# A change to a kernel

A Trainium2 kernel in raw Bass. Each change is traced through the code before it is run; then its result is given, and at the end why.

## The inputs

From the reference program:

~~~python
D_MODEL = 1024
BATCH = 1
SEQ = 256
DEPTH = 1
GRID_W = 64
CTX_LEN = 256
N_BRANCH = 3
D_BR = D_MODEL // 2
HY_ORDER = 2
HY_BANDS = 16
HY_POS_DIM = 1 + 2 * HY_BANDS
HY_FILTER_HID = 64
HY_DECAY_SLOW = 3.07
HY_DECAY_FAST = 15.35
FN_GROUPS = 4
FN_GROUP_W = D_BR // FN_GROUPS
ML_HEADS = 4
ML_HD = D_BR // ML_HEADS
ML_CHUNK = 128
ML_FGATE_LO = 3.0
ML_FGATE_HI = 6.0
P_HY = 3 * D_BR
P_FN = D_BR
P_ML = 4 * D_BR
P_MLG = 4 * ML_HEADS
P_GATE = N_BRANCH * D_MODEL
OFF_FN = P_HY
OFF_ML = OFF_FN + P_FN
OFF_MLG = OFF_ML + P_ML
OFF_GATE = OFF_MLG + P_MLG
P_TOT = OFF_GATE + P_GATE
MOE_GROUPS = 4
MOE_PER_GROUP = 4
MOE_EXPERTS = MOE_GROUPS * MOE_PER_GROUP
MOE_TOPK = 2
EXPERT_HID = D_MODEL // 4
EPS = 1e-6
DEPTH_2 = 2
HEAD_DIM = 64
D_MIX = D_MODEL
A_HEADS = (3 * D_MIX) // (8 * HEAD_DIM)
A_WIDTH = A_HEADS * HEAD_DIM
IDX_HEADS = 4
IDX_DIM = HEAD_DIM
DSA_TOPK_MAX = 256
B_HEADS = D_MIX // (4 * HEAD_DIM)
B_QK_DIM = HEAD_DIM // 2
B_WIDTH = B_HEADS * HEAD_DIM
def setup_inputs(seed=0):
    out = dict(first_inputs(seed))
    for name, value in second_inputs(seed + 1).items():
        if name != "x":
            out[name + "_2"] = value
    return out
def setup_inputs(seed=0):
    import zlib
    import numpy as np
    out = dict(_drawn_inputs(seed))
    spreads = {}
    factors = {'norm1_w': 3.059,
     'norm2_w': 5.322,
     'hy_f_freq': 3.845,
     'ml_conv_b': 8.0,
     'ml_norm_w': 5.69,
     'moe_rg_b': 8.0,
     'moe_re_b': 8.0,
     'diff_lambda_2': 3.7,
     'diff_subln_2': 8.0,
     'g_attn_2': 6.464,
     'g_ffn_2': 5.451,
     'g_final_2': 5.578}
    for name, (base, spread) in spreads.items():
        noise = np.random.default_rng([zlib.crc32(name.encode()), seed]).standard_normal(out[name].shape)
        drawn = base * np.exp(spread * noise) if base else spread * noise
        out[name] = __import__('jax').numpy.asarray(drawn.astype(out[name].dtype))
    for name, factor in factors.items():
        out[name] = (out[name] * factor).astype(out[name].dtype)
    return out
~~~

## The kernel

This version passes the check below. Parts that the changes do not touch are left out, as marked.

~~~python
import math
from contextlib import ExitStack
import concourse.bass as bass
import numpy as np
from concourse import mybir
F32 = mybir.dt.float32
I32 = mybir.dt.int32
ALU = mybir.AluOpType
ACT = mybir.ActivationFunctionType
AX = mybir.AxisListType
P = 128
T = 256
NT = T // P
D = 1024
KD = D // P
DBR = D // 2
# ... lines 17 to 27 left out
A_H, B_H, C_H, HD = 6, 4, 6, 64
O_QA, O_KA, O_VA, O_QI, O_KI, O_WI = 0, 384, 448, 512, 768, 832
O_QB, O_KB, O_VB, O_QC, O_KC, O_VC, D_IN = 836, 1092, 1348, 1604, 1988, 2372, 2756
# ... lines 31 to 37 left out
NS = 3
SLOT = 6144
# ... lines 40 to 66 left out
    for name, src, at, n in COLS:
# ... lines 68 to 91 left out
def shape_constants():
# ... lines 93 to 96 left out
    def rows(a):
# ... lines 98 to 134 left out
PASSES = ("q", "k", "kc", "v", "vc", "o", "vh", "x1", "x2", "fn")
# ... lines 136 to 138 left out
MERGE_ORDER = (2, 1, 0)
QUAD = 4608
def unit_order():
    loads, releases = ADA_UNITS[0:4], ADA_UNITS[0:4]
    for p, name in enumerate(PASSES):
        a, b = ADA_UNITS[4 + 2 * p:6 + 2 * p]
        unit = ("in1", IN1_UNIT[name])
# ... lines 146 to 152 left out
def half_done(sem, p, half):
    name = PASSES[p]
    if half and name not in ("k", "v"):
        return sem("units_used"), USED["in1"][IN1_UNIT[name]]
    return sem("half_mm"), sum(1 + (PASSES[i] in ("k", "v")) for i in range(p)) + 1 + half
NCELL, CELL = 9, NS * SLOT // 9
CAP, NB = 96, 3
# ... lines 160 to 163 left out
def unit_plan():
    plan, n, wide = {}, 0, 0
    used, full, cfull = [0] * NCELL, [0] * NS, [0] * NCELL
    order = {unit: i + 1 for i, unit in enumerate(RELEASES)}
    at, quads = [0] * (NS * SLOT // 512), [0] * 4
# ... lines 169 to 182 left out
    used = [max(at[4 * c:4 * c + 4]) for c in range(NCELL)]
    def narrow(cell):
        nonlocal n
        entry = (cell, used[cell], cfull[cell] + 1, n + 1)
        n += 1
        used[cell], cfull[cell] = n, cfull[cell] + 1
        return entry
    for name, count, body in STAGES:
        if body:
            steps = moe_steps(name)
            first, at, gu, dn = 3 * (wide % NS), 0, [], []
            for s in range(len(steps) + 1):
                if name == "moe2" and s and (s - 1) % 3 == 0:
                    first, at = (first + KD) % NCELL if s == 1 else first, 0
# ... lines 197 to 206 left out
        for _ in range(count):
# ... lines 208 to 210 left out
            used[3 * s:3 * s + 3], full[s] = [n] * 3, full[s] + 1
        plan[name] = (plan.get(name, ((),))[0] + tuple(entries),)
    return plan
PLAN = unit_plan()
USED = {}
for _i, (_n, _j) in enumerate(RELEASES):
    USED.setdefault(_n, {})[_j] = _i + 1
_at = len(RELEASES)
for _n, _k, _body in STAGES:
    for _i in range(_k):
# ... lines 221 to 239 stand in the diff
LAM_INIT = [0.8 - 0.6 * math.exp(-0.3 * l) for l in range(2)]
def build(nc, A, blob_in, out):
    with ExitStack() as ctx:
        def sb(name, shape, dt=F32):
            return ctx.enter_context(nc.sbuf_tensor(name, shape, dt))
        sems = {}
        def sem(name):
            if name not in sems:
                sems[name] = ctx.enter_context(nc.semaphore(name))
            return sems[name]
# ... lines 250 to 254 left out
        hT = sb("hT", [P, KD, T])
        late = sb("late", [P, 2 * D])
        grow = sb("grow", [P, 2, D])
        arena = sb("arena", [P, ARENA])
        rowv = sb("rowv", [P, 2 * DBR])
# ... lines 260 to 287 left out
        cosn = sb("cosn", [P, NT, 12])
        sinn = sb("sinn", [P, NT, 12])
        amx = sb("amx", [P, 2, 4])
        asum = sb("asum", [P, 2, 4])
        ars = sb("ars", [P, 2, 8])
        top = sb("top", [P, 8])
        wix = sb("wix", [P, NT, 4])
        ps = ctx.enter_context(nc.psum_tensor("ps", [P, 8, 512], F32))
        def const(name, n=P):
            o, w = CONST[name]
            return blob[0:n, o:o + w]
        def const2(name):
            return const(name).rearrange("p (b n) -> p b n", b=NT)
        def region(off, *shape):
            n = int(np.prod(shape))
            v = arena[:, off:off + n]
            if len(shape) == 1:
                return v
            names = "abcd"[:len(shape)]
            return v.rearrange(f"p ({' '.join(names)}) -> p {' '.join(names)}", **dict(zip(names, shape)))
        def col(name, k, n=1):
            return colv[:, COL[name] + k:COL[name] + k + n]
        ident = const("ident")
# ... lines 311 to 330 left out
        hTc = late[:, :].rearrange("p (k n) -> p k n", k=KD)
        all_ps = ps[:, :, :].rearrange("p b n -> p (b n)")
# ... lines 333 to 335 left out
        cell_full = [sem(f"cell{c}_full") for c in range(NCELL)]
        cells = ring[:, :, :].rearrange("p s n -> p (s n)").rearrange("p (c n) -> p c n", c=NCELL)
        DMA2 = 32
        used = sem("units_used")
# ... lines 340 to 345 stand in the diff
        def sq(b, o, ri):
            at_ = R_SQ + o * 2048 + b * 1024 + ri * DBR
            return arena[:, at_:at_ + DBR]
        rows_of = {name: nc.dram_tensor(f"rows_{name}", ((MOE_JOBS[name] - 1) * CAP, D), F32).ap() for name in MOE_JOBS}
# ... lines 350 to 352 left out
        def _(sp):
            def enter(entry):
                s, free, _ = entry
                if free:
                    sp.wait_ge(used, free)
                return s
            def columns(s, src, width, of=ring, ready=full):
                dst = of[:, s, 0:KD * width].rearrange("p (k n) -> p k n", k=KD)
                for a, b in ((0, 3), (3, 6), (6, 8)):
                    sp.dma_start(dst[:, a:b, :], src[a * P:b * P, :].rearrange("(k p) n -> p k n", p=P)).then_inc(ready[s], 16)
# ... lines 363 to 390 left out
            def gate_and_branch(s, j):
                k, half = MERGE_ORDER[j // 2], j % 2
                src = A["w_in"][0, :, GATE0 + (2 * k + half) * 512:GATE0 + (2 * k + half + 1) * 512]
                dst = ring[:, s, 0:4096].rearrange("p (k n) -> p k n", k=KD)
# ... lines 395 to 402 left out
            done = {}
            g1, u1, d1 = A["moe_w_gate"][0], A["moe_w_up"][0], A["moe_w_down"][0]
            g2, u2, d2 = A["w_exp_gate_2"][0], A["w_exp_up_2"][0], A["w_exp_down_2"][0]
            def gate_up_cell(name, step, k):
                job, c, width = moe_steps(name)[step]
                cell, free, _, _ = PLAN[name][0][step][k]
                sp.wait_ge(used, free)
                rows, base = slice(k * P, (k + 1) * P), 1024 * c
                for i, (w1, w2) in enumerate(((g1, g2), (u1, u2))):
                    dst = cells[:, cell, i * width:(i + 1) * width]
                    if name == "moe1":
                        sp.dma_start(dst.rearrange("p (e n) -> p e n", e=4),
                                     w1[4 * job:4 * job + 4, rows, :].rearrange("e p n -> p e n")).then_inc(cell_full[cell], 16)
                    else:
                        sp.dma_start(dst, w2[job, rows, base:base + width]).then_inc(cell_full[cell], 16)
            def down_cell(name, step, m):
                job, c, width = moe_steps(name)[step]
                cell, free, _, _ = PLAN[name][1][step][m]
                sp.wait_ge(used, free)
                dst = cells[:, cell, :].rearrange("p (r n) -> p r n", r=2)
# ... lines 423 to 449 left out
        def _(pool):
# ... lines 451 to 473 left out
            for i, name in enumerate(("moe1", "moe2")):
# ... lines 475 to 478 left out
                with pool.Else():
                    pool.wait_ge(sem(f"{name}_index"), 1)
                    pool.wait_ge(sem(f"{name}_stored"), 16 * (MOE_JOBS[name] - 1))
                    for t_ in range(picked[name]):
                        for b in range(NT):
                            dst = region((R_YA, R_YB)[t_], NT, D)[:, b, :]
# ... lines 485 to 489 left out
        def _(pe):
            mm = nc.tensor.matmul
            def unit(entry):
                s, _, n = entry
                pe.wait_ge(full[s], DMA3 * n)
                return s
            def w512(s, k, a=0, n=512, width=512):
                return ring[:, s, k * width + a:k * width + a + n]
# ... lines 498 to 505 left out
            def gate_rows(a):
                pe.wait_ge(sem("diag"), a + 1)
                for g in range(16):
                    last = mm(ps[:, 4 + g // 4, (g % 4) * P:(g % 4 + 1) * P], const("ones"), xn[:, g * P:(g + 1) * P],
                              start=True, stop=True)
                last.then_inc(sem("gaterow_mm"), 1)
# ... lines 512 to 575 left out
            def hT_part(name, k):
                if k % 2 == 0:
                    pe.wait_ge(sem("hT_low" if k < KD // 2 else "hT_high"), 2 * TRS.index(name) + 1 + (k % 4) // 2)
            def rows_by(s, src, bank, n=512, name=None):
                for b in range(NT):
                    for k in range(KD):
                        if b == 0 and name:
                            hT_part(name, k)
                        last = mm(ps[:, bank + b, 0:n], src[:, k, b * P:(b + 1) * P], w512(s, k, 0, n, n),
                                  start=k == 0, stop=k == KD - 1)
                return last
# ... lines 587 to 911 left out
            def moe_mm(name, i):
# ... lines 913 to 965 left out
                def spread(p):
                    b, half = divmod(p, 2)
                    mm(ps[:, p, :], selT[:, b * P:(b + 1) * P], ye[:, half * 512:(half + 1) * 512],
                       start=True, stop=True).then_inc(sem(f"{name}_spread"), 1)
                def small():
                    gather(0, 3)
                    gathered = 1
                    for s in range(len(steps) + 1):
# ... lines 974 to 987 left out
                        if s:
                            pj, pc, pw = steps[s - 1]
                            if pc == 0 and pj:
                                pe.wait_ge(sem(f"{name}_ye"), 2 * pj)
# ... lines 992 to 1045 left out
            def router(name, i):
                for r in range(2):
                    pe.wait_ge(sem("hT_high" if r else "hT_low"), 2 * TRS.index(name) + 2)
# ... lines 1049 to 1052 left out
                for b in range(NT):
                    last = mm(ps[:, 3, T + 32 * b:T + 32 * b + 20], scores_of[:, b * P:(b + 1) * P], const("strips")[:, 0:20],
                              start=True, stop=True)
                last.then_inc(sem("router_mm"), 1)
            pe.wait_ge(sem("merged"), 12)
            out_proj("out1", macc)
            turn("x2")
            router("x2", 0)
# ... lines 1061 to 1144 stand in the diff
                        last = nc.tensor.transpose(ps[:, 4 + k // 2, (k % 2) * T + b * P:(k % 2) * T + (b + 1) * P],
                                                   xn2[:, b, k * P:(k + 1) * P], ident)
                last.then_inc(sem("y_t"), 1)
                pe.wait_ge(sem("yT"), l + 1)
                out_proj(f"out2_{l}", hT)
                turn(f"f{l}")
                if l == 0:
                    for c, entry in enumerate(PLAN["ff"][0]):
# ... lines 1153 to 1159 left out
        def _(act):
            ac = nc.scalar.activation
            def sqrt_of(i, width, src, dst):
                act.wait_ge(sem("ms"), i)
                ac(dst, src, ACT.Sqrt).then_inc(sem("std"), 1)
# ... lines 1165 to 1177 left out
            act.dma_start(colv[:, :], A["columns"][:, :]).then_inc(sem("cols_in"), 16)
            act.dma_start(blob[:, 0:NEARLY], blob_in[:, 0:NEARLY]).then_inc(sem("ident_in"), 16)
            act.dma_start(h_flat[0:64, 0:NFILT], A["filter"][:, :]).then_inc(sem("filter_in"), 16)
            act.dma_start(x[:, :, :], A["x"][0].rearrange("(b p) d -> p b d", p=P)).then_inc(sem("x_in"), 16)
            act.dma_start(fw3, A["hy_f_w3"][0]).then_inc(sem("w3_in"), 16)
            act.dma_start(late[:, :].rearrange("p (b d) -> p b d", b=NT),
                          A["ctx"][0].rearrange("(b p) d -> p b d", p=P)).then_inc(sem("ctx_in"), 16)
            act.dma_start(blob[:, NEARLY:NFILTER], blob_in[:, NEARLY:NFILTER]).then_inc(sem("spectra_tables_in"), 16)
            def turned(n, dst, gain, shift, bank=4):
                act.wait_ge(sem("turned"), 2 * n)
                for k in range(KD // 2, KD):
                    last = ac(dst[:, k, :], ps[:, bank + k // 2, (k % 2) * T:(k % 2 + 1) * T], ACT.Identity,
                              bias=shift[:, k:k + 1], scale=gain[:, k:k + 1])
                    if k % 2:
                        last.then_inc(sem("hT_high"), 1)
            def strip_in(i):
# ... lines 1194 to 1196 left out
                ac(quads[:, s, 4096:4608], ps[:, 2, :], ACT.Copy).then_inc(sem("strip_in"), 1)
# ... lines 1198 to 1214 left out
            for b in range(NT):
                ac(region(R_EXP + 2048 * b, 2048), region(R_DEC, 2048), ACT.Exp, scale=const("tneg")[:, b:b + 1]).then_inc(sem("decay"), 1)
# ... lines 1217 to 1222 left out
            def z_in(name, half):
                p = PASSES.index(name)
                act.wait_ge(*half_done(sem, p, half))
                dst, b0 = targets[name]
# ... lines 1227 to 1293 left out
            def gate_sigmoid(n):
                k, half = MERGE_ORDER[n // 4], (n // 2) % 2
# ... lines 1296 to 1298 left out
                for i in range(2):
                    last = ac(sgm[:, n % 2, i, :], ps[:, 2 * (n % 2), i * T:(i + 1) * T], ACT.Sigmoid,
                              bias=col("bg", k * 8 + half * 4 + 2 * (n % 2) + i))
# ... lines 1302 to 1329 left out
            def moe_silu(name, i):
# ... lines 1331 to 1333 left out
                units = sum(len(x) for x in gu + dn) // jobs
                final = len(MOE_WIDTHS[name]) - 1
                he, sg, ye = region(R_HE, 2, KD, CAP), region(R_MG, 8, T), region(R_YE, D)
                def he_in(j, x0):
                    act.wait_ge(sem(f"{name}_gathered"), j + 1)
                    for k in range(KD // 2, KD):
                        last = ac(he[:, j % 2, k, :], ps[:, x0 + k // 4, (k % 4) * CAP:(k % 4 + 1) * CAP], ACT.Identity,
                                  bias=mod[:, 24 + k:25 + k], scale=ga[:, 8 + k:9 + k])
                    last.then_inc(sem(f"{name}_he"), 1)
                def small():
                    he_in(0, 3)
                    for s in range(len(steps) + 1):
                        a0, x0 = 3 * (s % 2), 3 * ((s + 1) % 2)
                        if s < len(steps):
# ... lines 1348 to 1350 left out
                            act.wait_ge(used, gu[s][-1][3])
# ... lines 1352 to 1355 left out
                        if s and steps[s - 1][1] == final:
                            j = steps[s - 1][0]
                            act.wait_ge(used, dn[s - 1][-1][3])
# ... lines 1359 to 1367 left out
                def large_silu(rounds, s):
                    act.wait_ge(used, rounds * units + gu[s][-1][3])
# ... lines 1370 to 1373 left out
                def large_rows(rounds, s):
                    act.wait_ge(used, rounds * units + dn[s][-1][3])
# ... lines 1376 to 1397 left out
            def router_in(i):
                act.wait_ge(sem("router_mm"), 2 * i + 1)
                ac(scores_of, ps[:, 3, 0:T], ACT.Copy).then_inc(sem("router_rows"), 1)
            act.wait_ge(sem("consts_in"), 16)
            block_stds(0)
            turned(3, hT, ga[:, 8:16], mod[:, 24:32])
            router_in(0)
            act.wait_ge(sem("rt_max"), 1)
            for b in range(NT):
                ac(rt[:, b, 24:28], rt[:, b, 0:4], ACT.Exp, bias=rt[:, b, 28:29], accum_out=rt[:, b, 29:30])
            ac(rt[:, :, 31:32], rt[:, :, 30:31], ACT.Exp).then_inc(sem("rt_exp"), 1)
            moe_silu("moe1", 0)
# ... lines 1410 to 1426 stand in the diff
                        act.wait_ge(sem("ix_used"), NT * l + qb)
# ... lines 1428 to 1455 stand in the diff
                block_stds(2 + 2 * l)
                turned(5 + 2 * l, hT, ga[:, 8:16], mod[:, 24:32])
                if l == 0:
# ... lines 1459 to 1463 left out
            ac(rt[:, :, 31:32], rt[:, :, 30:31], ACT.Exp).then_inc(sem("rt_exp"), 1)
# ... lines 1465 to 1467 left out
        def _(dve):
            v = nc.vector
            fence = dve.drain
            def bc(ap, *shape):
                return ap.to_broadcast(list(shape))
# ... lines 1473 to 1484 left out
            def ada_sum(a, u):
                s, _, n = PLAN[f"ada{a}"][0][u]
# ... lines 1487 to 1497 left out
            def mod_in(a, u0, u1, bank):
                dve.wait_ge(used, USED[f"ada{a}"][u1 - 1])
                v.tensor_copy(modn[:, 4 * u0:4 * u1], ps[:, bank, 4 * u0:4 * u1]).then_inc(sem("mod_in"), 1)
            v.memset(cstrip[:, :, :], 0.0).then_inc(sem("cstrip_zero"), 1)
            v.memset(dn[:, :], 0.0).then_inc(sem("act_ready"), 2)
            def rstd(i, src):
# ... lines 1504 to 1506 left out
                v.tensor_scalar(st[:, 0:2], st[:, 0:2], 1.0 / D, EPS, ALU.mult, ALU.add).then_inc(sem("ms"), 1)
# ... lines 1508 to 1545 left out
            for i, (b, o) in enumerate((b, o) for b in range(NT) for o in range(2)):
                bank = (0, 4, 6, 0)[i]
# ... lines 1548 to 1816 left out
            v.tensor_copy(grow[:, :, :].rearrange("p a n -> p (a n)"), all_ps[:, 2048:4096]).then_inc(sem("gaterow_in"), 1)
# ... lines 1818 to 1842 left out
            def gate_rows(a):
                for g in range(16):
                    c = 16 + g if g < 8 else 32 + g
                    last = v.tensor_scalar(xn[:, g * P:(g + 1) * P], ident, mod[:, c:c + 1], None, ALU.mult)
                last.then_inc(sem("diag"), 1)
                dve.wait_ge(sem("gaterow_mm"), a + 1)
                v.tensor_copy(grow[:, :, :].rearrange("p a n -> p (a n)"), all_ps[:, 2048:4096]).then_inc(sem("gaterow_in"), 1)
                fence()
# ... lines 1851 to 1941 left out
            def moe_act(name, i, between):
# ... lines 1943 to 1981 left out
                def index():
                    if name == "moe1":
                        hot = [msk[:, :, 0:jobs]]
                    else:
                        hot = [rt[:, :, 48:48 + jobs], rt[:, :, 56:56 + jobs]]
                    v.tensor_scalar(w_all[:, 0, 0:jobs], iota[:, 0:jobs], float(CAP), -float(CAP) - 1.0, ALU.mult, ALU.add)
                    fence()
                    v.tensor_tensor(pos[:, :, 0:jobs - 1], slots[:, :, 0:jobs - 1],
                                    bc(w_all[:, 0, 0:jobs - 1].unsqueeze(1), P, NT, jobs - 1), ALU.add)
                    fence()
                    for t_, h in enumerate(hot):
                        for b in range(NT):
                            v.tensor_tensor_reduce(w_all[:, 1, 0:jobs - 1], h[:, b, 0:jobs - 1], pos[:, b, 0:jobs - 1], 1.0, 0.0,
                                                   ALU.mult, ALU.add, rowx[:, 2 * t_ + b:2 * t_ + b + 1])
                            v.tensor_scalar(roww[:, 2 * t_ + b:2 * t_ + b + 1], h[:, b, jobs - 1:jobs], -1.0, 1.0, ALU.mult, ALU.add)
                            fence()
                            if name == "moe2":
                                v.tensor_tensor(roww[:, 2 * t_ + b:2 * t_ + b + 1], roww[:, 2 * t_ + b:2 * t_ + b + 1],
                                                rt[:, b, 35 + t_:36 + t_], ALU.mult)
                    n = NT * len(hot)
                    v.tensor_copy(rowi[:, 0:n], rowx[:, 0:n]).then_inc(sem(f"{name}_index"), 1)
                    fence()
# ... lines 2004 to 2079 left out
                def large():
# ... lines 2081 to 2099 left out
                    for b in range(NT):
                        add_gated(b, 0, D, ya[:, b, :], 1).then_inc(sem("block_in"), 1)
# ... lines 2102 to 2134 left out
                v.reciprocal(st[:, 12 + b:13 + b], st[:, 10 + b:11 + b])
                fence()
                v.tensor_scalar(xn2[:, b, :], x[:, b, :], st[:, 12 + b:13 + b], None, ALU.mult).then_inc(sem("normed"), 1)
            for l in range(2):
# ... lines 2139 to 2173 stand in the diff
                buf = (region(R_SM + 4 * T, 2, T), region(R_IX, 2, T))
                sc = [[buf[qb][:, i, 0:(qb + 1) * P] for i in range(2)] for qb in range(NT)]
                tops = (top[:, :], rt[:, 0, 0:8])
                for qb in range(NT):
                    ns = (qb + 1) * P
                    dve.wait_ge(sem("ix_in"), NT * l + qb + 1)
                    v.tensor_scalar(sc[qb][0], rel[:, 0, 0:ns], wix[:, qb, 0:1], None, ALU.mult)
# ... lines 2181 to 2195 left out
                for qb in range(NT):
                    v.tensor_scalar(sc[qb][1], sc[qb][0], TAKEN / 1.5, MASKED, ALU.is_gt, ALU.mult)
                fence()
                for qb in range(NT):
# ... lines 2200 to 2205 stand in the diff
                    ns = (qb + 1) * P
                    dve.wait_ge(sem("s_mm"), len(JOBS) * l + j + 1)
                    if j >= 2:
# ... lines 2209 to 2215 stand in the diff
                                           ).then_inc(sem("masked"), 1)
                    fence()
                    v.tensor_reduce(amx[:, j % 2, 0:n], sm[:, j % 2, 0:n, 0:ns], AX.X, ALU.max)
                    fence()
                    v.tensor_scalar(amx[:, j % 2, 0:n], amx[:, j % 2, 0:n], -1.0, None, ALU.mult).then_inc(sem("row_max"), 1)
                def probs(j):
                    br, h0, n, qb = JOBS[j]
                    ns = (qb + 1) * P
                    fence()
                    dve.wait_ge(sem("exped"), len(JOBS) * l + j + 1)
                    last = v.reciprocal(ars[:, j % 2, 0:n], asum[:, j % 2, 0:n])
                    if br == "B":
                        fence()
                        for i in range(0, n, 2):
                            v.tensor_scalar(sm[:, j % 2, i + 1, 0:ns], sm[:, j % 2, i + 1, 0:ns], ars[:, j % 2, i + 1:i + 2],
                                            lamt[:, 4 + l:5 + l], ALU.mult, ALU.mult)
                        fence()
# ... lines 2233 to 2246 stand in the diff
                        last = v.tensor_tensor(dst, src, bc(ars[:, j % 2, 0:n].unsqueeze(2), P, n, HD), ALU.mult)
                    else:
                        last = v.tensor_tensor(dst.rearrange("p (a b) n -> p b a n", a=2), src.rearrange("p (b a) n -> p b a n", b=2),
                                               bc(ars[:, j % 2, 0:4].rearrange("p (b a) -> p b a", b=2).unsqueeze(3), P, 2, 2, HD),
# ... lines 2251 to 2259 stand in the diff
                outputs_in(len(JOBS) - 1)
                fence()
                yb = xn2[:, :, A_H * HD:(A_H + B_H) * HD]
                sq2 = region(R_SM, NT, B_H * HD)
                v.tensor_tensor(sq2, yb, yb, ALU.mult)
                fence()
                v.tensor_reduce(st[:, 0:8], region(R_SM, 8, HD), AX.X, ALU.add)
                fence()
                v.tensor_scalar(st[:, 0:8], st[:, 0:8], 1.0 / HD, SUB_EPS, ALU.mult, ALU.add).then_inc(sem("ms"), 1)
# ... lines 2269 to 2284 left out
                if l == 0:
# ... lines 2286 to 2295 left out
                    add_gated(0, 0, D, all_ps[:, 2048:2048 + D], 1).then_inc(sem("block_in"), 1)
                    dve.wait_ge(used, USED["ff"][NCH - 1])
                    add_gated(1, 0, D, all_ps[:, 2048 + D:4096], 1).then_inc(sem("block_in"), 1)
# ... lines 2299 to 2328 left out
~~~

## The check

Each version is built for the chip and then run in the instruction-level simulator with its race detector on. The run must end, and the outputs must be finite and agree with the reference within bounds. A version can fail by a data race, a semaphore race, a deadlock, NaN or inf, wrong values, a read of memory that it has not written, or a refusal by the build. The simulator fills memory that was never written with NaN and refuses most reads of bytes that still belong to an earlier tile.

## Change 1, to the kernel above

~~~diff
--- before.py
+++ after.py
@@ -221,19 +221,25 @@
         USED.setdefault(_n, {})[len(USED[_n])] = _at + _i + 1
     _at += _k
 IN1_COLS = (ML0, ML0 + DBR, ML0 + 2 * DBR, ML0 + 3 * DBR, 0, DBR, 2 * DBR, 3 * DBR)
-IN2_COLS = tuple((c, min(512, D_IN - c)) for c in range(0, D_IN, 512))
+IN2_COLS = tuple((c, min(512, D_IN - c)) for c in (512, 1024, 1536, 0, 2048, 2560))
 ZQ, ZK, ZFN = 12, 16, 20
 R_Z, R_KF, R_KC, R_V1, R_OG, R_VT, ARENA = 0, 6144, 10240, 11264, 13328, 14352, 15376
 R_EXP, R_SQ, R_H3, R_DEC, R_FT, R_LAM = 6144, 6144, 10240, 3072, 14336, 15104
 R_PQ = {(0, 0): 0, (1, 0): 1024, (0, 1): 2048, (1, 1): 5120}
-R_PJ, R_FM, R_SM, R_PT, R_IX, R_SEL = 0, 5512, 10376, 12424, 13448, 13960
+R_PJ, R_FM, R_SM, R_PT, R_IX, R_SEL, R_ROT = 0, 5512, 10376, 12424, 13448, 13960, 14480
 R_SG, R_AT = 0, 512
 R_MG, R_MA, R_MT, R_YA, R_HE, R_SE, R_ST, R_YE, R_IOTA, R_MW, R_YB, R_ROW = 0, 2048, 4096, 6144, 8192, 9728, 9920, 10944, 11968, 12096, 12288, 14400
 FM_COLS = (0, 128, 256, 384, 320, 512, 640, 768, 704, 836, 964, 1092, 1220, 1604, 1732, 1860, 1988, 2116, 2244)
 FM_QA, FM_KA, FM_QI, FM_KI, FM_QB, FM_KB, FM_QC, FM_KC = 0, (3, 4), 5, (7, 8), 9, 11, 13, 16
 NFM = len(FM_COLS)
-JOBS = [(br, h0, n, qb) for br, h0, n in (("B", 0, 4), ("B", 4, 4), ("C", 0, 4), ("C", 4, 2), ("A", 0, 4), ("A", 4, 2))
+TURNS = {"index": (5, 9), "B": (9, 13), "A": (0, 4), "A_last": (4, 5), "C0": (13, 15), "C1": (15, 17), "C2": (17, 19)}
+TURN_BANK = {"index": 4, "B": 4, "A": 6, "A_last": 7, "C0": 2, "C1": 2, "C2": 2}
+def turned_count(l, name):
+    return len(TURNS) * l + list(TURNS).index(name) + 1
+JOBS = [(br, h0, n, qb) for br, h0, n in (("B", 0, 4), ("B", 4, 4), ("A", 0, 4), ("A", 4, 2), ("C", 0, 4), ("C", 4, 2))
         for qb in range(NT)]
+SCORE_BANK = [4 if j < 4 or j % 2 == 0 else 0 for j in range(len(JOBS))]
+OUT_BANK = [7 if j < 4 else 3 for j in range(len(JOBS))]
 RMS = ("x1", "ctx", "x2", "final1", "a0", "f0", "a1", "f1", "final2")
 TRS = ("x1", "ctx", "x2", "a0", "f0", "a1", "f1")
 PAIRS, TILE = {4: (0, 2, 1, 3), 2: (0, 1)}, {4: 1, 2: 2}
@@ -340,6 +346,7 @@
         DMA3 = 48
         N_ROWS_IN = 8
         scores_of = region(R_ST, T)
+        one_head = [rowv[:, :].rearrange("p (h n) -> p h n", h=4), late[:, 0:D].rearrange("p (h n) -> p h n", h=4)]
         def pq(b, o, ri):
             at_ = R_PQ[b, o] + ri * DBR
             return arena[:, at_:at_ + DBR]
@@ -1061,84 +1068,145 @@
             moe_mm("moe1", 0)
             for l in range(2):
                 turn(f"a{l}", 4 - 4 * l)
-                for j, ((c, w), entry) in enumerate(zip(IN2_COLS, PLAN[f"in2_{l}"][0])):
-                    s = unit(entry)
-                    if j == 2:
-                        pe.wait_ge(sem("gaterow_in"), l + 2)
-                    if j >= 4:
-                        pe.wait_ge(sem("pj_in"), 6 * l + j - 3)
-                    rows_by(s, hT, 2 * (j % 4), w, f"a{l}" if j == 0 else None).then_inc(used, 1)
-                    if j == 0:
-                        gate_rows(l + 1)
                 pj = region(R_PJ, NT, D_IN)
                 fm = region(R_FM, NFM, T)
-                pe.wait_ge(sem("roped"), l + 1)
-                n_t = -(-NFM // 4)
-                for q in range(n_t):
-                    if q >= 2:
-                        pe.wait_ge(sem("fm_in"), n_t * l + q - 1)
-                    for i in range(4 * q, min(NFM, 4 * q + 4)):
-                        for b in range(NT):
-                            last = nc.tensor.transpose(
-                                ps[:, 2 * (q % 2) + (i % 4) // 2, (i % 2) * T + b * P:(i % 2) * T + (b + 1) * P],
-                                pj[:, b, FM_COLS[i]:FM_COLS[i] + P], ident)
-                    last.then_inc(sem("fm_mm"), 1)
-                pe.wait_ge(sem("fm_in"), n_t * (l + 1))
-                for qb in range(NT):
-                    ns = (qb + 1) * P
-                    for h in range(4):
-                        p0 = 64 * (h % 2)
-                        last = mm(ps[:, 4 + 2 * qb + h % 2, (h // 2) * T:(h // 2) * T + ns],
-                                  fm[p0:p0 + 64, FM_QI + h // 2, qb * P:(qb + 1) * P], fm[p0:p0 + 64, FM_KI[h % 2], 0:ns],
-                                  start=True, stop=True)
-                    last.then_inc(sem("ix_mm"), 1)
                 sm = region(R_SM, 2, 4, T)
                 pt = region(R_PT, 4, NT, P)
+                jobs0 = len(JOBS) * l
+                def project(j, b, ks):
+                    w, entry = IN2_COLS[j][1], PLAN[f"in2_{l}"][0][j]
+                    if b == 0 and ks[0] == 0:
+                        unit(entry)
+                        if j >= 2:
+                            pe.wait_ge(sem("pj_in"), 6 * l + j - 1)
+                    for k in ks:
+                        if j == 0 and b == 0:
+                            hT_part(f"a{l}", k)
+                        last = mm(ps[:, 2 * (j % 2) + b, 0:w], hT[:, k, b * P:(b + 1) * P], w512(entry[0], k, 0, w, w),
+                                  start=k == 0, stop=k == KD - 1)
+                    if b and ks[-1] == KD - 1:
+                        last.then_inc(used, 1)
+                whole, first, second = range(KD), range(KD // 2), range(KD // 2, KD)
+                def turn_heads(name):
+                    i0, i1 = TURNS[name]
+                    for i in range(i0, i1):
+                        for b in range(NT):
+                            o = (i - i0) * T + b * P
+                            last = nc.tensor.transpose(ps[:, TURN_BANK[name] + o // 512, o % 512:o % 512 + P],
+                                                       pj[:, b, FM_COLS[i]:FM_COLS[i] + P], ident)
+                    last.then_inc(sem("fm_mm"), 1)
+                def heads_turned(name):
+                    pe.wait_ge(sem("fm_in"), turned_count(l, name))
+                def index_scores():
+                    heads_turned("index")
+                    for qb in range(NT):
+                        ns = (qb + 1) * P
+                        for h in range(4):
+                            p0 = 64 * (h % 2)
+                            last = mm(ps[:, 4 + 2 * qb + h % 2, (h // 2) * T:(h // 2) * T + ns],
+                                      fm[p0:p0 + 64, FM_QI + h // 2, qb * P:(qb + 1) * P], fm[p0:p0 + 64, FM_KI[h % 2], 0:ns],
+                                      start=True, stop=True)
+                        last.then_inc(sem("ix_mm"), 1)
                 def scores(j):
                     br, h0, n, qb = JOBS[j]
                     ns = (qb + 1) * P
-                    if j >= 2:
-                        pe.wait_ge(sem("masked"), len(JOBS) * l + j - 1)
-                    if j == 0:
-                        pe.wait_ge(sem("qb_masked"), l + 1)
+                    if j:
+                        pe.wait_ge(sem("masked"), jobs0 + (j if j <= 4 else j - 1))
                     for k in range(n):
                         if br == "B":
-                            i, tile = k, k
-                            q_, k_ = hT[:, h0 + i, :], fm[:, FM_KB + h0 // 4, :]
+                            tile = k
+                            q_, k_ = one_head[h0 // 4][:, k, :], fm[:, FM_KB + h0 // 4, :]
                         else:
                             i, tile = PAIRS[n][k], TILE[n] * k
                             h = h0 + i
                             rows = slice(64 * (h % 2), 64 * (h % 2) + 64)
                             q_ = fm[rows, (FM_QA if br == "A" else FM_QC) + h // 2, :]
                             k_ = fm[rows, FM_KA[h % 2] if br == "A" else FM_KC + h // 2, :]
-                        last = mm(ps[:, 2 * (j % 2) + tile // 2, (tile % 2) * T:(tile % 2) * T + ns],
+                        last = mm(ps[:, SCORE_BANK[j] + tile // 2, (tile % 2) * T:(tile % 2) * T + ns],
                                   q_[:, qb * P:(qb + 1) * P], k_[:, 0:ns], start=True, stop=True)
                     last.then_inc(sem("s_mm"), 1)
-                scores(0)
-                scores(1)
-                for j, (br, h0, n, qb) in enumerate(JOBS):
-                    if j + 2 < len(JOBS):
-                        scores(j + 2)
-                    done = len(JOBS) * l + j
-                    heads = n // 2 if br == "B" else n
-                    pe.wait_ge(sem("probs"), done + 1)
-                    if j == 0:
-                        pe.wait_ge(sem("ix_in"), 2 * (l + 1))
-                    for i in range(heads):
+                def probs_turn(j):
+                    br, h0, n, qb = JOBS[j]
+                    if br == "B":
+                        pe.wait_ge(sem("probs"), 4 * l + j + 1)
+                    else:
+                        pe.wait_ge(sem("exped"), jobs0 + j + 1)
+                    if j == 4:
+                        pe.wait_ge(sem("o_in"), jobs0 + j)
+                    for i in range(n // 2 if br == "B" else n):
                         for sbk in range(qb + 1):
                             src = sm[:, j % 2, 2 * i if br == "B" else i, sbk * P:(sbk + 1) * P]
                             o = (i * 2 + sbk) * P
-                            last = nc.tensor.transpose(ps[:, 4 + o // 512, o % 512:o % 512 + P], src, ident)
+                            last = nc.tensor.transpose(ps[:, 6 + o // 512, o % 512:o % 512 + P], src, ident)
                     last.then_inc(sem("pt_mm"), 1)
-                    pe.wait_ge(sem("pt_in"), done + 1)
-                    if j >= 2:
-                        pe.wait_ge(sem("o_in"), done - 1)
-                    for i in range(heads):
+                def values(j):
+                    br, h0, n, qb = JOBS[j]
+                    pe.wait_ge(sem("pt_in"), jobs0 + j + 1)
+                    if j:
+                        pe.wait_ge(sem("o_in"), jobs0 + j)
+                    for i in range(n // 2 if br == "B" else n):
                         v_ = {"A": O_VA, "B": O_VB + (h0 // 2 + i) * HD, "C": O_VC + (h0 + PAIRS[n][i]) * HD}[br]
                         for sbk in range(qb + 1):
-                            last = mm(ps[:, 6 + j % 2, i * HD:(i + 1) * HD], pt[:, i, sbk, :], pj[:, sbk, v_:v_ + HD],
+                            last = mm(ps[:, OUT_BANK[j], i * HD:(i + 1) * HD], pt[:, i, sbk, :], pj[:, sbk, v_:v_ + HD],
                                       start=sbk == 0, stop=sbk == qb)
                     last.then_inc(sem("o_mm"), 1)
+                project(0, 0, whole)
+                project(0, 1, whole)
+                gate_rows(l + 1)
+                project(1, 0, whole)
+                pe.wait_ge(sem("gaterow_in"), l + 2)
+                pe.wait_ge(sem("roped"), 4 * l + 1)
+                turn_heads("index")
+                project(1, 1, whole)
+                index_scores()
+                project(2, 0, whole)
+                project(2, 1, whole)
+                project(3, 0, whole)
+                pe.wait_ge(sem("ix_in"), 2 * (l + 1))
+                pe.wait_ge(sem("roped"), 4 * l + 2)
+                turn_heads("B")
+                project(3, 1, first)
+                heads_turned("B")
+                pe.wait_ge(sem("qb_masked"), l + 1)
+                scores(0)
+                project(3, 1, second)
+                scores(1)
+                project(4, 0, first)
+                pe.wait_ge(sem("roped"), 4 * l + 3)
+                turn_heads("A")
+                project(4, 0, second)
+                heads_turned("A")
+                turn_heads("A_last")
+                probs_turn(0)
+                scores(2)
+                project(4, 1, first)
+                heads_turned("A_last")
+                values(0)
+                probs_turn(1)
+                scores(3)
+                project(4, 1, second)
+                values(1)
+                project(5, 0, whole)
+                probs_turn(2)
+                scores(4)
+                project(5, 1, whole)
+                values(2)
+                probs_turn(3)
+                pe.wait_ge(sem("pj_in"), 6 * (l + 1))
+                scores(5)
+                values(3)
+                pe.wait_ge(sem("roped"), 4 * l + 4)
+                turn_heads("C0")
+                for j in range(4, len(JOBS)):
+                    probs_turn(j)
+                    if j + 2 < len(JOBS):
+                        if j == 6:
+                            heads_turned("C2")
+                        scores(j + 2)
+                    values(j)
+                    if j < 6:
+                        heads_turned(f"C{j - 4}")
+                        turn_heads(f"C{j - 3}")
                 pe.wait_ge(sem("y_rows"), l + 1)
                 for k in range(KD):
                     for b in range(NT):
@@ -1410,17 +1478,39 @@
             block_stds(1, again=True)
             for l in range(2):
                 turned(4 + 2 * l, hT, ga, mod, 4 - 4 * l)
-                for j, (c, w) in enumerate(IN2_COLS):
+                fm = region(R_FM, NFM, T)
+                sm = region(R_SM, 2, 4, T)
+                pt = region(R_PT, 4 * NT * P)
+                jobs0 = len(JOBS) * l
+                def project_in(j):
+                    c, w = IN2_COLS[j]
                     act.wait_ge(used, USED[f"in2_{l}"][j])
-                    bank = 2 * (j % 4)
+                    bank = 2 * (j % 2)
                     ac(region(R_PJ, NT, D_IN)[:, :, c:c + w], ps[:, bank:bank + 2, 0:w], ACT.Copy).then_inc(sem("pj_in"), 1)
-                n_t = -(-NFM // 4)
-                fm = region(R_FM, NFM, T)
-                for q in range(n_t):
-                    act.wait_ge(sem("fm_mm"), n_t * l + q + 1)
-                    n = min(4, NFM - 4 * q)
-                    src = ps[:, 2 * (q % 2):2 * (q % 2) + 2, :].rearrange("p b (a n) -> p (b a) n", a=2)
-                    ac(fm[:, 4 * q:4 * q + n, :], src[:, 0:n, :], ACT.Copy).then_inc(sem("fm_in"), 1)
+                def heads_in(name):
+                    i0, i1 = TURNS[name]
+                    act.wait_ge(sem("fm_mm"), turned_count(l, name))
+                    at = TURN_BANK[name] * 512
+                    ac(region(R_FM, NFM * T)[:, i0 * T:i1 * T], all_ps[:, at:at + (i1 - i0) * T], ACT.Copy).then_inc(sem("fm_in"), 1)
+                def exps(j):
+                    _, _, n, qb = JOBS[j]
+                    ns = (qb + 1) * P
+                    act.wait_ge(sem("row_max"), jobs0 + j + 1)
+                    for i in range(n):
+                        last = ac(sm[:, j % 2, i, 0:ns], sm[:, j % 2, i, 0:ns], ACT.Exp, bias=amx[:, j % 2, i:i + 1],
+                                  accum_out=asum[:, j % 2, i:i + 1])
+                    last.then_inc(sem("exped"), 1)
+                def probs_in(j):
+                    br, h0, n, qb = JOBS[j]
+                    heads = n // 2 if br == "B" else n
+                    act.wait_ge(sem("pt_mm"), jobs0 + j + 1)
+                    dst, src_ = pt[:, 0:heads * 2 * P], all_ps[:, 3072:3072 + heads * 2 * P]
+                    if qb == 0:
+                        dst, src_ = (t.rearrange("p (h s n) -> p h s n", s=2, n=P)[:, :, 0, :] for t in (dst, src_))
+                    ac(dst, src_, ACT.Copy).then_inc(sem("pt_in"), 1)
+                project_in(0)
+                heads_in("index")
+                project_in(1)
                 for qb in range(NT):
                     act.wait_ge(sem("ix_mm"), NT * l + qb + 1)
                     if qb:
@@ -1428,28 +1518,29 @@
                     ns = (qb + 1) * P
                     src = ps[:, 4 + 2 * qb:6 + 2 * qb, :].rearrange("p b (a n) -> p (b a) n", a=2)
                     ac(region(R_SM, 4, T)[:, :, 0:ns], src[:, :, 0:ns], ACT.Relu).then_inc(sem("ix_in"), 1)
-                sm = region(R_SM, 2, 4, T)
-                pt = region(R_PT, 4 * NT * P)
-                def exps(j):
-                    _, _, n, qb = JOBS[j]
-                    ns = (qb + 1) * P
-                    act.wait_ge(sem("row_max"), len(JOBS) * l + j + 1)
-                    for i in range(n):
-                        last = ac(sm[:, j % 2, i, 0:ns], sm[:, j % 2, i, 0:ns], ACT.Exp, bias=amx[:, j % 2, i:i + 1],
-                                  accum_out=asum[:, j % 2, i:i + 1])
-                    last.then_inc(sem("exped"), 1)
+                project_in(2)
+                heads_in("B")
                 exps(0)
-                for j, (br, h0, n, qb) in enumerate(JOBS):
+                project_in(3)
+                heads_in("A")
+                exps(1)
+                heads_in("A_last")
+                probs_in(0)
+                exps(2)
+                probs_in(1)
+                project_in(4)
+                exps(3)
+                probs_in(2)
+                project_in(5)
+                exps(4)
+                probs_in(3)
+                heads_in("C0")
+                for j in range(4, len(JOBS)):
                     if j + 1 < len(JOBS):
                         exps(j + 1)
-                    heads = n // 2 if br == "B" else n
-                    act.wait_ge(sem("pt_mm"), len(JOBS) * l + j + 1)
-                    if qb:
-                        ac(pt[:, 0:heads * 2 * P], all_ps[:, 2048:2048 + heads * 2 * P], ACT.Copy).then_inc(sem("pt_in"), 1)
-                    else:
-                        ac(pt[:, 0:heads * 2 * P].rearrange("p (h s n) -> p h s n", s=2, n=P)[:, :, 0, :],
-                           all_ps[:, 2048:2048 + heads * 2 * P].rearrange("p (h s n) -> p h s n", s=2, n=P)[:, :, 0, :],
-                           ACT.Copy).then_inc(sem("pt_in"), 1)
+                    probs_in(j)
+                    if j < 6:
+                        heads_in(f"C{j - 3}")
                 sqrt_of(4 + l, 8, st[:, 0:8], st[:, 8:16])
                 act.wait_ge(sem("y_t"), l + 1)
                 ac(hT[:, :, :], ps[:, 4:8, :].rearrange("p b (a n) -> p (b a) n", a=2), ACT.Copy).then_inc(sem("yT"), 1)
@@ -2139,35 +2230,23 @@
                 norm_columns(4 + 2 * l, hT, ga, mod, 4 - 4 * l)
                 gate_rows(l + 1)
                 pj = region(R_PJ, NT, D_IN)
-                spans = ((O_QA, A_H + 1, HD, 8, 0), (O_QI, 5, HD, 8, 0), (O_QB, 16, 32, 4, 8), (O_QC, 2 * C_H, HD, 8, 0))
-                at = [R_SM + b * 1024 for b in range(NT)]
-                for off, heads, w, half, f in spans:
-                    end = off + heads * w
-                    dve.wait_ge(sem("pj_in"), 6 * l + next(j for j, (c, n) in enumerate(IN2_COLS) if c + n >= end) + 1)
-                    n, parts = heads * half, []
-                    for b in range(NT):
-                        heads_ = pj[:, b, off:end].rearrange("p (h n) -> p h n", n=w)
-                        x1, x2 = heads_[:, :, 0:half], heads_[:, :, half:2 * half]
-                        c_, s_ = (bc(t[:, b, f:f + half].unsqueeze(1), P, heads, half) for t in (cosn, sinn))
-                        t_ = [region(at[b] + i * n, heads, half) for i in range(4)]
-                        at[b] += 4 * n
-                        for t, a_, w_ in zip(t_, (x1, x2, x2, x1), (c_, s_, c_, s_)):
-                            v.tensor_tensor(t, a_, w_, ALU.mult)
-                        parts.append((x1, x2, t_))
+                jobs0 = len(JOBS) * l
+                def rotate(units, off, heads, w, half, f):
+                    dve.wait_ge(sem("pj_in"), 6 * l + units)
+                    rows = pj[:, :, off:off + heads * w].rearrange("p b (h n) -> p b h n", n=w)
+                    x1, x2 = rows[:, :, :, 0:half], rows[:, :, :, half:2 * half]
+                    c_, s_ = (bc(t[:, :, f:f + half].unsqueeze(2), P, NT, heads, half) for t in (cosn, sinn))
+                    n = NT * heads * half
+                    t_ = [region(R_ROT + i * n, NT, heads, half) for i in range(4)]
+                    for t, a_, w_ in zip(t_, (x1, x2, x2, x1), (c_, s_, c_, s_)):
+                        v.tensor_tensor(t, a_, w_, ALU.mult)
                     fence()
-                    for x1, x2, t_ in parts:
-                        v.tensor_tensor(x1, t_[0], t_[1], ALU.subtract)
-                        last = v.tensor_tensor(x2, t_[2], t_[3], ALU.add)
-                dve.wait_ge(sem("pj_in"), 6 * (l + 1))
-                for b in range(NT):
-                    last = v.tensor_scalar(wix[:, b, :], pj[:, b, O_WI:O_WI + 4], 0.5 * 0.125, None, ALU.mult)
-                last.then_inc(sem("roped"), 1)
-                fence()
-                dve.wait_ge(sem("fm_in"), -(-NFM // 4) * (l + 1))
-                fm = region(R_FM, NFM, T)
-                for i in range(2 * B_H):
-                    last = v.tensor_scalar(hT[:, i, :], fm[:, FM_QB + i // 4, :], const("quarter")[:, i % 4:i % 4 + 1], None, ALU.mult)
-                last.then_inc(sem("qb_masked"), 1)
+                    v.tensor_tensor(x1, t_[0], t_[1], ALU.subtract)
+                    v.tensor_tensor(x2, t_[2], t_[3], ALU.add).then_inc(sem("roped"), 1)
+                    fence()
+                dve.wait_ge(sem("pj_in"), 6 * l + 1)
+                v.tensor_scalar(wix[:, :, :], pj[:, :, O_WI:O_WI + 4], 0.5 * 0.125, None, ALU.mult)
+                rotate(1, O_QI, 5, HD, 8, 0)
                 causal = const2("causal")
                 sel = region(R_SEL, 2, T)
                 rel = region(R_SM, 4, T)
@@ -2200,6 +2279,13 @@
                     ns = (qb + 1) * P
                     v.tensor_tensor(sel[:, qb, 0:ns], sc[qb][1], causal[:, qb, 0:ns], ALU.add)
                 fence()
+                rotate(2, O_QB, 16, 32, 4, 8)
+                dve.wait_ge(sem("fm_in"), turned_count(l, "B"))
+                fm = region(R_FM, NFM, T)
+                for i in range(2 * B_H):
+                    last = v.tensor_scalar(one_head[i // 4][:, i % 4, :], fm[:, FM_QB + i // 4, :], const("quarter")[:, i % 4:i % 4 + 1],
+                                           None, ALU.mult)
+                last.then_inc(sem("qb_masked"), 1)
                 sm = region(R_SM, 2, 4, T)
                 def mask_scores(j):
                     br, h0, n, qb = JOBS[j]
@@ -2209,7 +2295,7 @@
                         dve.wait_ge(sem("pt_mm"), len(JOBS) * l + j - 1)
                     scale = float(32 if br == "B" else HD) ** -0.5
                     mask = (sel if br == "A" else causal)[:, qb, 0:ns]
-                    bank = 2 * (j % 2)
+                    bank = SCORE_BANK[j]
                     s_ = ps[:, bank:bank + 2, :].rearrange("p b (a n) -> p (b a) n", a=2)
                     s_ = s_[:, 0:n, 0:ns] if br == "B" or n == 4 else s_[:, 0:4:2, 0:ns]
                     v.scalar_tensor_tensor(sm[:, j % 2, 0:n, 0:ns], s_, scale, bc(mask.unsqueeze(1), P, n, ns), ALU.mult, ALU.add
@@ -2233,14 +2319,14 @@
                         for i in range(0, n, 2):
                             last = v.scalar_tensor_tensor(sm[:, j % 2, i, 0:ns], sm[:, j % 2, i, 0:ns], ars[:, j % 2, i:i + 1],
                                                           sm[:, j % 2, i + 1, 0:ns], ALU.mult, ALU.subtract)
-                    last.then_inc(sem("probs"), 1)
+                        last.then_inc(sem("probs"), 1)
                 def outputs_in(j):
                     br, h0, n, qb = JOBS[j]
                     dve.wait_ge(sem("o_mm"), len(JOBS) * l + j + 1)
                     heads = n // 2 if br == "B" else n
                     c = {"A": h0 * HD, "B": A_H * HD + h0 // 2 * HD, "C": (A_H + B_H + h0) * HD}[br]
                     dst = xn2[:, qb, c:c + heads * HD].rearrange("p (h n) -> p h n", n=HD)
-                    src = ps[:, 6 + j % 2, 0:heads * HD].rearrange("p (h n) -> p h n", n=HD)
+                    src = ps[:, OUT_BANK[j], 0:heads * HD].rearrange("p (h n) -> p h n", n=HD)
                     if br == "B":
                         last = v.tensor_copy(dst, src)
                     elif n == 2:
@@ -2251,9 +2337,12 @@
                                                ALU.mult)
                     last.then_inc(sem("o_in"), 1)
                 mask_scores(0)
+                rotate(4, O_QA, A_H + 1, HD, 8, 0)
                 for j in range(len(JOBS)):
                     if j + 1 < len(JOBS):
                         mask_scores(j + 1)
+                    if j == 2:
+                        rotate(5, O_QC, 2 * C_H, HD, 8, 0)
                     probs(j)
                     if j:
                         outputs_in(j - 1)
~~~

### Trace

1. The hunks in order.
- `IN2_COLS` becomes (512, 1024, 1536, 0, 2048, 2560). `R_ROT` = 14480 is new, along with `TURNS`, `TURN_BANK`, `turned_count`, a B, A, C order for `JOBS`, `SCORE_BANK` and `OUT_BANK`.
- `one_head` is a view of `rowv` and `late[:, 0:D]`.
- PE: projections use banks 0-3, split by row block and by k. Head turns use banks 4-5, 6-7, 7 and 2; score, turn and value products are interleaved. Semaphores: `pj_in`, `roped`, `fm_mm`/`fm_in`, `masked`, `probs`/`exped`, `pt_mm`/`pt_in`, `o_mm`/`o_in`.
- ACT: `project_in`, `heads_in`, `exps` and `probs_in` in a hand-written order.
- DVE: four `rotate` calls, `qb_masked` moved later, `probs` incremented only for B, new banks in `mask_scores` and `outputs_in`.

2. Columns. Widths by position stay 512 ×5 and 2756-2560 = 196. Rotations: QI 512..832 needs unit 0 and waits `pj_in` 1; QB 836..1348 needs units 0 and 1 and waits 2; QA 0..448 lies in position 3 and waits 4; QC 1604..2372 needs positions 2 and 4 and waits 5. `wix` reads 832..836, in unit 0. All five match.

3. Scratch space. `R_SEL` ends at 13960+512 = 14472, below 14480. The largest rotation has n = 2·12·8 = 192, so it ends at 14480+768 = 15248, below 15376. The temporaries are x1c, x2s, x2c, x1s, then t0-t1 and t2+t3, which is the old formula. Fences stand between products and sums and after the sums, so reuse of `R_ROT` is ordered. Each operand has three free dimensions, which fits the three 3-D patterns the Trainium skill page on DVE scalar operands gives for this layout.

4. Head indices. "index" 5..8 reads pj columns 512..896, all unit 0. Does its read of 836..896 race with the QB rotation? `rotate(2, ...)` follows the DVE wait on `ix_in`, which follows `ix_mm`, issued after these transposes: closed. "A" reads 0..512 and "A_last" 320..448, both position 3, after `roped` 4l+3. C0, C1, C2 hold 13-14, 15-16, 17-18. Job 8 (C, heads 0-3) needs q 13,14 and k 16,17; `scores(8)` is issued at j == 6 after `heads_turned("C2")`. PE and ACT both take the seven turns in dictionary order, so `turned_count` agrees.

5. Opening banks, l=0. `project(0)` fills 0,1; its `hT_part` waits cover the turned data, including l=1, where `turn` used banks 0-3: k=0 waits for the first pair, which was bank 0, and all pairs are out before bank 1. `gate_rows` fills 4-7, and `gaterow_in` l+2 frees them before `turn_heads("index")` writes 4,5. `index_scores` waits for `fm_in`, then writes 4,5 and 6,7. `project(2)` waits `pj_in` 1 for banks 0,1, and `project(3)` waits 2 for banks 2,3.

6. Split accumulation. `project(3, 1, first)` leaves bank 3 open while `scores(0)` starts groups in 4,5. Is an open sum lost? The Trainium skill's PSUM page confines the clear to the written bank. `project(4, 0, ...)` in bank 0 is crossed by turns to 6,7; `project(4, 1, ...)` in bank 1 by values in 7, turns in 6 and scores in 4,5. None shares a bank, and `start=k == 0` does not repeat in a second half.

7. B stage, first trips. "B" turns write 4,5 after `ix_in` 2(l+1). `scores(0)` waits for `fm_in` and `qb_masked`. `scores(1)` reuses 4,5 after `masked` 1. "A" writes 6,7 after `ix_in`; `heads_turned("A")` precedes "A_last" in 7 and `probs_turn(0)` in 6. B has two heads, so o ≤ 384 and only bank 6 is touched while ACT reads 7. `values(0)` writes 7 after `heads_turned("A_last")`. `values(1)` waits `o_in` 1 before writing 7 again.

8. Deadlock walk. ACT: `exps(0)` needs `row_max` 1, which DVE gives before `rotate(4)`; `project_in(3)` needs PE's second half, issued after `scores(0)` with no further wait. Then `rotate(4)` passes, `roped` 3 releases "A", and DVE's `mask_scores(1)` releases `exps(1)`. ACT then runs `heads_in("A_last")`, `probs_in(0)`, `exps(2)`, `probs_in(1)`, `project_in(4)`. DVE at j=2 does `mask_scores(3)`, then `rotate(5)`, waiting `pj_in` 5. That needs `used` from `project(4, 1, second)`, which PE issues before `values(1)`; `exps(2)` needs `mask_scores(2)`, already done. PE's `project(5, 0)` waits only `pj_in` 4. `probs_turn(2)` follows DVE `probs(2)`, whose `exped` 3 came from `exps(2)`. No cycle.

9. Change to A. `scores(4)` waits `masked` 4 and uses 4,5. `scores(5)` uses 0,1, free by `pj_in` 6, which PE waits on just before; ACT reaches `project_in(5)` after `exps(3)` and `probs_in(2)`, both fed. `probs_turn(4)` widens to 6,7: the wait on `o_in` jobs0+4 means `outputs_in(3)` has emptied bank 7. DVE reaches it after `mask_scores(5)` (scores issued) and `probs(4)` (`exps(4)` precedes `probs_in(3)` on ACT). C0 goes to bank 2 and outputs to bank 3, both drained by `pj_in` 6.

10. Later trips. `scores(6)` waits `masked` jobs0+5, so job 4's banks 4,5 were read; `scores(7)` waits jobs0+6, so job 5's 0,1 were read; `scores(11)` waits jobs0+10, covering job 9. j=5: ACT does `exps(6)`, `probs_in(5)`, `heads_in("C2")`; PE waits for that at j=6. j=11: no new score, `probs_turn(11)` waits `exped` jobs0+12, `values(11)` waits `o_in` jobs0+11. `outputs_in(11)` ends the set.

11. A and C now transpose after `exped` while DVE reads only `asum`. Could DVE overwrite `sm`? `mask_scores(j)` waits for `pt_mm` of job j-2. `pt` is single: `probs_in(j+1)` waits for a transpose issued behind `values(j)`, and the TensorE page says matmuls complete in program order. `probs` gets 4 increments per layer, matching 4l+j+1. ACT reads offset 3072, which is bank 6.

12. Values: VB 1348..1604 needs positions 1 and 2, covered by `pj_in` 3 before `project(4)`. VA sits in position 3, and VC up to 2756 comes after `pj_in` 6. The QC rotation begins at 1604, where VB ends.

13. `one_head`: each buffer is 1024 = 4·256 columns, written by DVE before `qb_masked` and read by jobs 0-3. DVE passes all `s_mm` waits of layer 0 before rewriting them. `hT` stays intact for positions 4 and 5. Any other late-phase use of `rowv` and `late` is in lines left out; printed lines show `late` only for context data used earlier.

14. The counts, banks and wait order all close. The riskiest access is the turn of job 4 into bank 7, closed by `pe.wait_ge(sem("o_in"), jobs0 + j)`. What stays open is the unseen use of `rowv` and `late`. The forecast is a pass.

Verdict before the run: it passes the check (chance of passing: 83 in 100).

### Result

The version passed the check. It also gave the right result on a Trainium2 chip.

## Why change 1 passed

A near version failed with a data race:

~~~text
PsumBankConflict: PSUM bank conflict (core 0): PE WRITE(ps) and the earlier PE WRITE(ps) both use PSUM bank 4, partitions 0-31, and nothing orders them: the earlier instruction is PE instruction #2642 and engine PE is only synchronized with PE instructions through #2637. PSUM collision: two Tensor Engine matmuls from different row tiles (stationary operands at SBUF partitions 0 and 32, tiling mode 32x128) write the same PSUM bank quadrant (partitions 0-127 and 0-127) without ordering. The PE array runs different row tiles of one tiling mode concurrently; on trn2 this is NRT error 1004 (PSUM_COLLISION) at 4 or more fp32 columns per matmul and silently wrong sums at 1-2 columns.
[cut]
~~~

From that version to this one:

~~~diff
--- before.py
+++ after.py
@@ -347,4 +347,5 @@
         N_ROWS_IN = 8
         scores_of = region(R_ST, T)
+        one_head = [rowv[:, :].rearrange("p (h n) -> p h n", h=4), late[:, 0:D].rearrange("p (h n) -> p h n", h=4)]
         def pq(b, o, ri):
             at_ = R_PQ[b, o] + ri * DBR
@@ -1114,6 +1115,6 @@
                     for k in range(n):
                         if br == "B":
-                            tile, rows = k, slice(32 * k, 32 * k + 32)
-                            q_, k_ = fm[rows, FM_QB + h0 // 4, :], fm[rows, FM_KB + h0 // 4, :]
+                            tile = k
+                            q_, k_ = one_head[h0 // 4][:, k, :], fm[:, FM_KB + h0 // 4, :]
                         else:
                             i, tile = PAIRS[n][k], TILE[n] * k
@@ -1167,4 +1168,5 @@
                 project(3, 1, first)
                 heads_turned("B")
+                pe.wait_ge(sem("qb_masked"), l + 1)
                 scores(0)
                 project(3, 1, second)
@@ -2279,4 +2281,10 @@
                 fence()
                 rotate(2, O_QB, 16, 32, 4, 8)
+                dve.wait_ge(sem("fm_in"), turned_count(l, "B"))
+                fm = region(R_FM, NFM, T)
+                for i in range(2 * B_H):
+                    last = v.tensor_scalar(one_head[i // 4][:, i % 4, :], fm[:, FM_QB + i // 4, :], const("quarter")[:, i % 4:i % 4 + 1],
+                                           None, ALU.mult)
+                last.then_inc(sem("qb_masked"), 1)
                 sm = region(R_SM, 2, 4, T)
                 def mask_scores(j):
~~~

The riskiest place is branch B's scores. Each head has only 32 q and 32 k rows, and tiles 0 and 1 share bank 4 when `SCORE_BANK[j]` is 4.

The near version sliced both operands with `slice(32 * k, 32 * k + 32)`. Successive matmuls then came from row tiles at partitions 0 and 32, in mode 32x128, and wrote one bank with no wait between them. The message names exactly that, in bank 4. The Trainium skill's PSUM page states the same rule: different row tiles may not write one bank at the same time.

This version uses `q_, k_ = one_head[h0 // 4][:, k, :], fm[:, FM_KB + h0 // 4, :]`, so every B matmul contracts over all 128 partitions. The DVE multiply by `const("quarter")` likely zeroes the other heads' rows; the table's contents are left out. The copy sits in `rowv` and `late` because `hT` still feeds later projections. `pe.wait_ge(sem("qb_masked"), l + 1)` orders its writes before `scores(0)`.

A and C still use 64-row tiles. `PAIRS` and `TILE` put even heads in the first bank and odd heads in the second: heads 0, 2 then 1, 3, or tiles 0 and 2 when n is 2. The index scores do the same through `h % 2`.

The trace in hindsight. The forecast was right, but no step weighed row tiles, the hazard that the near version's message shows. Step 7 decided the B stage by waits and banks, and step 13 checked `one_head` for space and order, not for its 128-partition contraction. Neither checked the 64-row tiles of A, C and the index. Step 8 is false in "`project(5, 0)` waits only `pj_in` 4": `unit(entry)` also waits `full[s]` at `DMA3 * n`; at layer l the other count is 6l+4. Step 13 rested on left-out lines for later use of `rowv` and `late`; the pass settles that doubt for the simulated run, and the correct chip result agrees with it.

To carry over. When a change reslices or moves the operands of small-contraction matmuls, list each matmul's start partition, tiling mode and output bank quadrant, and check that different row tiles of one tiling mode never write the same PSUM bank quadrant without a wait or an explicit drain between them.
